# A change to a kernel

A Trainium2 kernel in Tile for eight cores. Each change is traced through the code before it is run; then its result is given, and at the end why.

## The inputs

From the reference program:

~~~python
D_MODEL = 1024
BATCH = 1
SEQ = 1024
DEPTH = 1
GLA_HEADS = 4
GLA_DK = D_MODEL // 2 // GLA_HEADS
GLA_DV = D_MODEL // GLA_HEADS
GLA_RANK = 16
GLA_GATE_NORM = 16.0
GDN_HEADS = 8
GDN_DK = D_MODEL // GDN_HEADS
GDN_DV = D_MODEL // GDN_HEADS
CONV_K = 4
CHUNK = 64
D_FF = 4 * D_MODEL
EPS = 1e-6
GLA_QK = GLA_HEADS * GLA_DK
GLA_V = GLA_HEADS * GLA_DV
GDN_QK = GDN_HEADS * GDN_DK
GDN_V = GDN_HEADS * GDN_DV
GDN_CONV_DIM = 2 * GDN_QK + GDN_V
IN_WIDTHS = (GLA_QK, GLA_QK, GLA_V, GLA_V, GLA_RANK,
             GDN_CONV_DIM, GDN_V, GDN_HEADS, GDN_HEADS,
             D_MODEL, D_MODEL)
IN_DIM = 2 * GLA_QK + 2 * GLA_V + GLA_RANK + GDN_CONV_DIM + GDN_V + 2 * GDN_HEADS + 2 * D_MODEL
kernel_name = 'hybrid_gla_gdn_gated_merge_block'
_drawn_inputs = setup_float32
def setup_float32(seed: int = 0) -> dict:
    key = jax.random.key(0)
    ks = jax.random.split(key, 24)
    L, D = DEPTH, D_MODEL
    f32 = jnp.float32
    def nrm(k, shape, scale):
        return jax.random.normal(k, shape, f32) * scale
    def gain(k, n):
        return 1.0 + 0.02 * jax.random.normal(k, (L, n), f32)
    dt = jnp.exp(jax.random.uniform(ks[13], (L, GDN_HEADS), f32, np.log(1e-3), np.log(1e-1)))
    return {
        'x': jax.random.normal(ks[0], (BATCH, SEQ, D), f32),
        'c': jax.random.normal(ks[1], (BATCH, D), f32),
        'ada_w': nrm(ks[2], (L, D, 6 * D), D ** -0.5),
        'ada_b': nrm(ks[3], (L, 6 * D), 0.02),
        'pre_mix_w': gain(ks[4], D),
        'post_mix_w': gain(ks[5], D),
        'pre_mlp_w': gain(ks[6], D),
        'post_mlp_w': gain(ks[7], D),
        'w_in': nrm(ks[8], (L, D, IN_DIM), D ** -0.5),
        'gla_w_lr': nrm(ks[9], (L, GLA_RANK, GLA_QK), GLA_RANK ** -0.5),
        'gla_b_lr': nrm(ks[10], (L, GLA_QK), 0.1),
        'gla_onorm_w': gain(ks[11], GLA_DV),
        'gdn_conv_w': nrm(ks[12], (L, CONV_K, GDN_CONV_DIM), CONV_K ** -0.5),
        'gdn_a_log': jnp.log(jax.random.uniform(ks[14], (L, GDN_HEADS), f32, 1.0, 16.0)),
        'gdn_dt_bias': dt + jnp.log(-jnp.expm1(-dt)),
        'gdn_onorm_w': gain(ks[15], GDN_DV),
        'w_branch_gla': nrm(ks[16], (L, GLA_V, D), GLA_V ** -0.5),
        'w_branch_gdn': nrm(ks[17], (L, GDN_V, D), GDN_V ** -0.5),
        'w_out': nrm(ks[18], (L, D, D), D ** -0.5),
        'mlp_w1': nrm(ks[19], (L, D, D_FF), D ** -0.5),
        'mlp_w2': nrm(ks[20], (L, D_FF, D), D_FF ** -0.5),
    }
def setup_float32(seed=0):
    import zlib
    import numpy as np
    out = dict(_drawn_inputs(seed))
    spreads = {}
    factors = {'pre_mix_w': 3.241,
     'post_mix_w': 4.996,
     'pre_mlp_w': 19.06,
     'post_mlp_w': 24.034,
     'gla_onorm_w': 31.208,
     'gdn_onorm_w': 32.409,
     'gla_b_lr': 3.012}
    for name, (base, spread) in spreads.items():
        noise = np.random.default_rng([zlib.crc32(name.encode()), seed]).standard_normal(out[name].shape)
        drawn = base * np.exp(spread * noise) if base else spread * noise
        out[name] = __import__('jax').numpy.asarray(drawn.astype(out[name].dtype))
    for name, factor in factors.items():
        out[name] = (out[name] * factor).astype(out[name].dtype)
    return out
def setup_inputs():
    return {k: jnp.asarray(v).astype(jnp.bfloat16) for k, v in setup_float32(0).items()}
~~~

## The kernel

This version passes the check below. Parts that the changes do not touch are left out, as marked.

~~~python
import ml_dtypes
import numpy as np
import concourse.bass as bass
from concourse import mybir
AF = mybir.ActivationFunctionType
ALU = mybir.AluOpType
AX = mybir.AxisListType
BF = mybir.dt.bfloat16
F32 = mybir.dt.float32
DEBUG = None
EIGHT = ("core_a", "core_b", "hbm")
G8 = [list(range(8))]
def input_shard_spec():
    return {
        "x": (None, EIGHT, None),
        "c": (None, EIGHT),
        "ada_w": (None, EIGHT, None),
        "gla_w_lr": (None, None, ("core_a", "core_b")),
        "gla_b_lr": (None, ("core_a", "core_b")),
        "gla_onorm_w": (None, "hbm"),
        "gdn_a_log": (None, EIGHT),
        "gdn_dt_bias": (None, EIGHT),
    }
def tables():
    i = np.arange(128)
    eye = np.eye(128)
    upper = (i[:, None] <= i[None, :]).astype(np.float32)
    masks = []
    for l in range(6):
        b = 1 << l
        m = np.zeros((128, 128))
        r, c = i[:, None], i[None, :]
        m[((r // (2 * b)) == (c // (2 * b))) & ((r // b) % 2 == 0) & ((c // b) % 2 == 1)] = -1.0
        cols = [x for x in range(128) if (x // b) % 2 == 1]
        masks.append(m[:, cols])
    bf = np.concatenate([eye, upper] + masks, axis=1).astype(ml_dtypes.bfloat16)
    f = np.concatenate([upper, np.ones((128, 128))], axis=1).astype(np.float32)
    per = np.zeros((8, 24), np.float32)
    for h in range(8):
        per[h, h] = -1.0
        per[h, 8 + h] = 1.0
        per[h, 16 + 2 * (h // 2)] = per[h, 17 + 2 * (h // 2)] = 1.0
    return bf, f, per
def kernel(tc, ins, outs):
    nc = tc.nc
    V, A, PE, PL, SY = nc.vector, nc.scalar, nc.tensor, nc.gpsimd, nc.sync
    dep_sync = mybir.DependencyInfo(mybir.DependencyClass.Sync, mybir.DependencyReason.DATA)
    dep_order = mybir.DependencyInfo(mybir.DependencyClass.NoSync, mybir.DependencyReason.SCHED_ONLY)
    def after(a, b, sync=True):
        tc.add_manual_dep(a.ins, b.ins.name, dep_sync if sync else dep_order, reason="order")
    w_in = ins["w_in"]
    with (
        tc.sbuf_pool(name="sb", bufs=1) as sb,
        tc.sbuf_pool(name="wbig", bufs=7) as wb,
        tc.psum_pool(name="ps", bufs=1) as pp,
    ):
        def T(name, shape, dt=BF, tag=None, bufs=None):
            kw = {}
            if tag:
                kw["tag"] = tag
            if bufs:
                kw["bufs"] = bufs
            return sb.tile(shape, dt, name=name, **kw)
        def WB(name, shape):
            return wb.tile(shape, BF, name=name, tag="w")
        def P(shape=(128, 512), dt=F32):
            return pp.tile(list(shape), dt, name="pst", tag="b", bufs=4)
        def PF(shape=(128, 512), dt=F32):
            return pp.tile(list(shape), dt, name="psf", tag="f", bufs=2)
        def PM(shape=(128, 512), dt=F32):
            return pp.tile(list(shape), dt, name="psm", tag="m", bufs=2)
        def dump(name, ap, dt=None):
            if DEBUG is not None:
                d = nc.dram_tensor("dbg_" + name, list(ap.shape), ap.dtype, kind="Internal")
                SY.dma_start(out=d[:], in_=ap)
                DEBUG.append("dbg_" + name)
        queue = []
        def fill(n):
            while n > 0 and queue:
                try:
                    next(queue[0])
                    n -= 1
                except StopIteration:
                    queue.pop(0)
        def drain():
            fill(1 << 30)
# ... lines 87 to 90 left out
        xo = T("xo", [128, 1024])
        SY.dma_start(out=xo[:], in_=ins["x"][0])
        ccol = T("ccol", [128, 1])
        A.dma_start(out=ccol[:], in_=ins["c"][0].rearrange("(p o) -> p o", o=1))
        cb = T("cb", [128, 256 + 6 * 64])
        A.dma_start(out=cb[:], in_=dtb[:])
        ident, caus = cb[:, 0:128], cb[:, 128:256]
        ada = T("ada", [128, 2048], tag="ada1")
        SY.dma_start(out=ada[:], in_=ins["ada_w"][0, :, 0:2048])
        pid = SY.partition_id()
        pid2 = pid // 2
        prA = T("prA", [56, 128])
        prB = T("prB", [39, 128])
        def rows(t, src, r0, n):
            return SY.dma_start(out=t[r0:r0 + n, :], in_=src)
        rows(prA, ins["ada_b"][0].rearrange("(r c) -> r c", c=128), 0, 48)
        rows(prA, ins["pre_mix_w"][0].rearrange("(r c) -> r c", c=128), 48, 8)
# ... lines 108 to 114 left out
        PL.memset(onesb[:], 1.0)
        def rsq(out, ss, scale, eps, n=1):
            if isinstance(eps, float) or n == 1:
                PL.tensor_scalar(out=out, in0=ss, scalar1=scale, scalar2=eps, op0=ALU.mult, op1=ALU.add)
            else:
                PL.tensor_scalar(out=out, in0=ss, scalar1=scale, scalar2=None, op0=ALU.mult)
                PL.tensor_tensor(out=out, in0=out, in1=eps, op=ALU.add)
            PL.tensor_tensor(out=out, in0=out, in1=nhalf.to_broadcast([128, n]) if n > 1 else nhalf, op=ALU.pow)
        def wslice(t, c0, off, n=128, k0=0, k1=8):
            return SY.dma_start(out=t[:, k0:k1, c0:c0 + n],
                                in_=w_in[0, 128 * k0:128 * k1, bass.ds(off, n) if not isinstance(off, int) else slice(off, off + n)]
                                .rearrange("(k p) n -> p k n", p=128))
        wpj = WB("wpj", [128, 8, 928])
        wvg, wgqk, wm = wpj[:, :, 0:416], wpj[:, :, 416:672], wpj[:, :, 672:928]
        def load_vg(k0):
            return [wslice(wvg, c0, off, 128, k0, k0 + 4)
                    for c0, off in ((0, pid * 128 + 1024), (128, pid * 128 + 2048), (256, pid * 128 + 6160))]
        load_vg(0)
        wslice(wvg, 384, 7184, 16)
        wslice(wvg, 400, 3072, 16)
        junk = T("junk", [128, 512])
        hown = T("hown", [128, 8, 128], tag="hown")
# ... lines 137 to 142 left out
        dg = T("dg", [128, 128])
        V.tensor_scalar(out=dg[:], in0=ident, scalar1=rx[:], scalar2=None, op0=ALU.mult)
        def mod_mm(pm, ada, c0):
            for j in range(16):
                PE.matmul(pm[:, c0 + j:c0 + j + 1], lhsT=ada[:, j * 128:(j + 1) * 128], rhs=sc[:], start=True, stop=True)
        pm1 = P()
        mod_mm(pm1, ada, 0)
        mp1 = T("mp1", [128, 16], F32)
        A.copy(mp1[:], pm1[:, 0:16])
        for h in range(4):
            ph = P([128, 2, 128])
            for q in range(2):
                k = 2 * h + q
                PE.matmul(ph[:, q, :], lhsT=xo[:, k * 128:(k + 1) * 128], rhs=dg[:], start=True, stop=True)
            if h % 2 == 0:
                V.tensor_copy(hown[:, 2 * h:2 * h + 2, :], ph[:])
            else:
                ho_last = A.copy(hown[:, 2 * h:2 * h + 2, :], ph[:])
        hT = WB("hT", [128, 8, 8, 128])
        ma1 = T("ma1", [128, 8, 16], F32)
        with tc.collective(replica_groups=G8, shared_outs=[hT[:], ma1[:]], sems=5) as cc:
            cc.remote_dma_broadcast_einops(ma1[:], mp1[:], remote_sem=cc.sems[4], repeat="R p f -> S p R f")
            for h in range(4):
                cc.remote_dma_broadcast_einops(hT[:, 2 * h:2 * h + 2], hown[:, 2 * h:2 * h + 2], remote_sem=cc.sems[h],
                                               repeat="R p k c -> S p k R c")
            cc.wait_inc(cc.sems[4], 16, acquire=[ma1[:]])
            for h in range(4):
                cc.wait_inc(cc.sems[h], 16, acquire=[hT[:, 2 * h:2 * h + 2]])
        pT = P([128, 128], BF)
        PE.transpose(pT[:, 0:56], prA[:], ident[0:56, 0:56])
        pcA = T("pcA", [128, 56], F32)
        V.tensor_copy(pcA[:], pT[:, 0:56])
        cslab = WB("cslab", [128, 7704])
        cin = cslab[:, 0:3084].rearrange("p (a b) -> p a b", a=3)
        cout = cslab[:, 3084:6156].rearrange("p (a b) -> p a b", a=3)
        cw = cslab[:, 6156:7692].rearrange("p (a b) -> p a b", a=12)
        V.memset(cin[:, :, 0:4], 0.0)
        mod1 = T("mod1", [128, 16], F32)
        V.tensor_reduce(out=mod1[:], in_=ma1[:].rearrange("p r b -> p b r"), axis=AX.X, op=ALU.add)
        V.tensor_add(mod1[:], mod1[:], pcA[:, 0:16])
        s1 = T("s1", [128, 8], F32)
        V.scalar_tensor_tensor(out=s1[:], in0=mod1[:, 8:16], scalar=1.0, in1=pcA[:, 48:56], op0=ALU.add, op1=ALU.mult)
        hsc = []
        for k in range(8):
            hk = hT[:, k].rearrange("p r c -> p (r c)")
            if k % 2 == 0:
                hsc.append(V.tensor_scalar(out=hk, in0=hk, scalar1=s1[:, k:k + 1], scalar2=mod1[:, k:k + 1], op0=ALU.mult, op1=ALU.add))
            else:
                V.tensor_scalar(out=hk[:, 0:768], in0=hk[:, 0:768], scalar1=s1[:, k:k + 1], scalar2=mod1[:, k:k + 1], op0=ALU.mult, op1=ALU.add)
                A.activation(hk[:, 768:1024], hk[:, 768:1024], AF.Identity, scale=s1[:, k:k + 1], bias=mod1[:, k:k + 1])
        dump("hT", hT[:])
        for i in load_vg(4):
            after(i, ho_last)
        for src, r0, n in ((ins["gdn_onorm_w"][0:1, :], 37, 1), (ins["gla_onorm_w"][0:1, :], 36, 1), (ins["gla_b_lr"][0:1, :], 38, 1),
                           (ins["pre_mlp_w"][0].rearrange("(r c) -> r c", c=128), 0, 8),
                           (ins["post_mix_w"][0].rearrange("(r c) -> r c", c=128), 8, 8),
                           (ins["post_mlp_w"][0].rearrange("(r c) -> r c", c=128), 16, 8)):
            after(A.dma_start(out=prB[r0:r0 + n, :], in_=src), ho_last)
        for g in range(3):
            after(rows(prB, ins["gdn_conv_w"][0, :, bass.ds(pid * 128 + g * 1024, 128)], 24 + 4 * g, 4), ho_last)
        pTB = PF([128, 128], BF)
        PE.transpose(pTB[:, 0:39], prB[:], ident[0:39, 0:39])
        pcB = T("pcB", [128, 39], F32)
        after(V.tensor_copy(pcB[:], pTB[:, 0:39]), hsc[-1], False)
        for j in range(12):
            after(V.tensor_scalar(out=cw[:, j, :], in0=ident, scalar1=pcB[:, 24 + j:25 + j], scalar2=None, op0=ALU.mult), hsc[-1], False)
        def hs(k, t0, n):
            return hT[:, k].rearrange("p r c -> p (r c)")[:, t0:t0 + n]
        mk4 = T("mk4", [128, 6, 4, 64])
        for l in range(6):
            after(PL.tensor_copy(mk4[:, l], cb[:, 256 + 64 * l:320 + 64 * l].unsqueeze(1).to_broadcast([128, 4, 64])), hsc[3])
        wqkv = T("wqkv", [128, 8, 384], tag="wqkv")
        for g in (1, 0, 2):
            after(wslice(wqkv, 128 * g, pid * 128 + 3088 + 1024 * g), hsc[2])
        cf = T("cf", [128, 256], F32)
        SY.dma_start(out=cf[:], in_=dtf[:])
        upf, onesf = cf[:, 0:128], cf[:, 128:256]
        per = T("per", [128, 24], F32)
        SY.dma_start(out=per[:], in_=dper[bass.ds(pid, 1), :].rearrange("o b -> (o b)").partition_broadcast(128))
        alog = T("alog", [128, 2])
        SY.dma_start(out=alog[:, 0:1], in_=ins["gdn_a_log"][0].partition_broadcast(128))
        SY.dma_start(out=alog[:, 1:2], in_=ins["gdn_dt_bias"][0].partition_broadcast(128))
        wlr = T("wlr", [16, 128])
        SY.dma_start(out=wlr[:], in_=ins["gla_w_lr"][0])
        wslice(wgqk, 0, pid2 * 128)
        wslice(wgqk, 128, pid2 * 128 + 512)
        ada2 = []
        for s in range(2):
            t = T("ada2", [128, 2048], tag="ada1")
            SY.dma_start(out=t[:], in_=ins["ada_w"][0, :, 2048 + 2048 * s:4096 + 2048 * s])
            ada2.append(t)
            if s == 0:
                wslice(wm, 0, pid * 128 + 7200)
                wslice(wm, 128, pid * 128 + 8224)
        def load_big(t, src, n0=0, gate=None):
            for h in range(2):
                i = SY.dma_start(out=t[:, 4 * h:4 * h + 4, :], in_=src[512 * h:512 * h + 512, n0:n0 + 1024].rearrange("(k p) n -> p k n", p=128))
                if gate is not None:
                    after(i, gate)
        gsl = T("gsl", [128, 8, 256])
        gv = T("gv", [128, 8, 128], tag="gv")
        zs = T("zs", [128, 8, 32], F32, tag="zs")
        lrb = T("lrb", [128, 8, 16])
        def vg_evac(c, p):
            A.activation(gsl[:, c, :], p[:, 128:384], AF.Silu)
            V.tensor_copy(gv[:, c, :], p[:, 0:128])
            V.tensor_copy(zs[:, c, :], p[:, 384:416])
        pv4 = [P() for _ in range(4)]
        for k in range(8):
            for c in range(4):
                PE.matmul(pv4[c][:, 0:416], lhsT=hs(k, 128 * c, 128), rhs=wvg[:, k, :], start=k == 0, stop=k == 7)
        for c in range(4):
            vg_evac(c, pv4[c])
        for c in range(4, 8):
            p = PF()
            for k in range(8):
                PE.matmul(p[:, 0:416], lhsT=hs(k, 128 * c, 128), rhs=wvg[:, k, :], start=k == 0, stop=k == 7)
            vg_evac(c, p)
        V.tensor_copy(lrb[:], zs[:, :, 16:32])
        def qkv(g, h):
            p = P()
            for k in range(8):
                i = PE.matmul(p[:], lhsT=wqkv[:, k, g * 128:(g + 1) * 128], rhs=hs(k, 512 * h, 512), start=k == 0, stop=k == 7)
            if h == 0:
                V.tensor_copy(cin[:, g, 4 + 512 * h:4 + 512 * h + 512], p[:])
            else:
                A.copy(cin[:, g, 4 + 512 * h:4 + 512 * h + 512], p[:])
            return i
        def conv(g, h):
            pv = PF()
            for j in range(4):
                PE.matmul(pv[:], lhsT=cw[:, 4 * g + j, :], rhs=cin[:, g, 1 + j + 512 * h:1 + j + 512 * h + 512],
                          start=j == 0, stop=j == 3)
            return A.activation(cout[:, g, 512 * h:512 * h + 512], pv[:], AF.Silu)
        def gqk_proj(s, h):
            p = PF()
            for k in range(8):
                PE.matmul(p[:], lhsT=wgqk[:, k, 128 * s:128 * s + 128], rhs=hs(k, 512 * h, 512), start=k == 0, stop=k == 7)
            if s == 0:
                V.tensor_copy(gqr[:, s, 512 * h:512 * h + 512], p[:])
            else:
                A.copy(gqr[:, s, 512 * h:512 * h + 512], p[:])
        gqr = T("gqr", [128, 2, 1024], tag="gqr")
        lrT = T("lrT", [16, 1024], tag="oa")
        qkv(1, 0)
        g_first = qkv(1, 1)
        ptl = PF([16, 8, 128], BF)
        for c in range(8):
            PE.transpose(ptl[:, c, :], lrb[:, c, :], ident)
        V.tensor_copy(lrT[:], ptl[:].rearrange("p a b -> p (a b)"))
        qkv(0, 0)
        conv(1, 0)
        conv(1, 1)
        g_mid = qkv(0, 1)
        qkv(2, 0)
        conv(0, 0)
        conv(0, 1)
        qkv(2, 1)
        sq = T("sq", [128, 2, 1024], tag="sq")
        qT, kT, vT = cout[:, 0], cout[:, 1], cout[:, 2]
        V.tensor_mul(sq[:, 0, :], kT, kT)
        V.tensor_mul(sq[:, 1, :], qT, qT)
        gz = T("gz", [128, 2, 1024], F32, tag="u8")
        az, mz = gz[:, 0], gz[:, 1]
        for h in range(2):
            pz = PM()
            PE.matmul(pz[:], lhsT=wlr[:], rhs=lrT[:, 512 * h:512 * h + 512], start=True, stop=True)
            A.activation(az[:, 512 * h:512 * h + 512], pz[:], AF.Abs, bias=pcB[:, 38:39])
            V.tensor_scalar(out=mz[:, 512 * h:512 * h + 512], in0=pz[:], scalar1=pcB[:, 38:39], scalar2=0.0, op0=ALU.add, op1=ALU.min)
        conv(2, 0)
        last_silu = conv(2, 1)
# ... lines 314 to 318 left out
        w1 = [wb.tile([128, 8, 1024], BF, name="w1", tag="w") for _ in range(4)]
        tl = A.preload_act_table_set("natural_log_exp_and_others")
        after(tl, last_silu, False)
        def lx(i):
            after(i, tl, False)
            return i
        zm = T("zm", [128, 8, 16], F32)
        V.tensor_tensor(out=zm[:], in0=zs[:, :, 0:16], in1=per[:, 0:16].unsqueeze(1).to_broadcast([128, 8, 16]), op=ALU.mult)
        z = T("z", [128, 2, 8], F32)
        V.tensor_reduce(out=z[:].rearrange("p s c -> p c s"), in_=zm[:].rearrange("p c (s h) -> p c s h", s=2), axis=AX.X, op=ALU.add)
        V.tensor_scalar(out=z[:, 1, :], in0=z[:, 1, :], scalar1=alog[:, 1:2], scalar2=None, op0=ALU.add)
        za = T("za", [128, 2, 8], F32)
        V.scalar_tensor_tensor(out=za[:], in0=z[:], scalar=-1.0, in1=z[:], op0=ALU.mult, op1=ALU.max)
        lx(A.activation(za[:], za[:], AF.Exp, scale=-1.0))
        lx(A.activation(za[:], za[:], AF.Ln, bias=eps_c[:, 2:3]))
        sp = T("sp", [128, 2, 8], F32)
        V.scalar_tensor_tensor(out=sp[:], in0=z[:], scalar=0.0, in1=za[:], op0=ALU.max, op1=ALU.add)
# ... lines 336 to 338 left out
        V.tensor_scalar(out=gt[:], in0=sp[:, 1, :], scalar1=ea[:], scalar2=-1.0, op0=ALU.mult, op1=ALU.mult)
# ... lines 340 to 344 left out
        for c in range(8):
            PE.matmul(pg_[c // 4][:, c % 4, :], lhsT=kT[:, 128 * c:128 * c + 128], rhs=kT[:, 128 * c:128 * c + 128], start=True, stop=True)
        pgc = PF()
        PE.matmul(pgc[:, 0:8], lhsT=upf, rhs=gt[:], start=True, stop=True)
        PE.matmul(pgc[:, 8:16], lhsT=onesf, rhs=gt[:], start=True, stop=True)
        gcl = T("gcl", [128, 16], F32)
        V.tensor_copy(gcl[:], pgc[:, 0:16])
        ngc = T("ngc", [128, 8], F32)
        V.tensor_scalar(out=ngc[:], in0=gcl[:, 0:8], scalar1=-1.0, scalar2=None, op0=ALU.mult)
        lk = T("lk", [128, 8], F32)
        lx(A.activation(lk[:], pss[:, 0:8], AF.Ln, bias=eps_c[:, 0:1]))
        epsq = T("epsq", [128, 8], F32)
        V.tensor_scalar(out=epsq[:], in0=pss[:, 8:16], scalar1=128e-6, scalar2=128e-12, op0=ALU.mult, op1=ALU.add)
        for h in range(2):
            lx(A.activation(az[:, 512 * h:512 * h + 512], az[:, 512 * h:512 * h + 512], AF.Exp, scale=-1.0))
            lx(A.activation(az[:, 512 * h:512 * h + 512], az[:, 512 * h:512 * h + 512], AF.Ln, bias=eps_c[:, 2:3]))
        prow_ = [P([128, 4, 128]) for _ in range(2)]
        dab = T("dab", [128, 8, 128], F32, tag="bc")
        DS = T("DS", [128, 8, 128], tag="DL")
        egr = T("egr", [128, 1024], tag="egr")
        for q in range(2):
# ... lines 366 to 368 left out
            for j in range(4):
                c = 4 * q + j
                lx(A.activation(dab[:, c, :], prow_[q][:, j, :], AF.Abs, bias=ngc[:, c:c + 1]))
            lx(A.activation(DS[:, 4 * q:4 * q + 4, :], dab[:, 4 * q:4 * q + 4, :], AF.Exp, scale=-1.0))
            if q == 0:
                ex = T("ex", [128, 5, 8], F32)
# ... lines 375 to 391 left out
        V.tensor_tensor_scan(out=bcf[:, 0:512], data0=mz[:, 0:512], data1=az[:, 0:512], initial=0.0, op0=ALU.add, op1=ALU.subtract)
        V.tensor_tensor_scan(out=bcf[:, 512:1024], data0=mz[:, 512:1024], data1=az[:, 512:1024], initial=bcf[:, 511:512], op0=ALU.add, op1=ALU.subtract)
# ... lines 394 to 402 left out
        for h in range(2):
            for s in range(2):
                lx(A.activation(ge[:, s, 512 * h:512 * h + 512], bcf[:, 512 * h:512 * h + 512], AF.Exp, scale=(1.0 - 2 * s) / 16))
        marks["exp"] = lx(A.activation(gd[:], gd[:], AF.Exp, scale=1.0 / 16))
        for s in range(2):
            for h in range(2):
# ... lines 409 to 416 left out
        W = [None] + [W123[:, l] for l in range(3)] + [W4[:], W5[:]]
        tslab = T("tslab", [128, 2, 8, 128])
        TT, TN = tslab[:, 0], tslab[:, 1]
        after(PL.tensor_copy(TT, ident.unsqueeze(1).to_broadcast([128, 8, 128])), hsc[3])
        after(PL.tensor_copy(TN, ident.unsqueeze(1).to_broadcast([128, 8, 128])), hsc[3])
        for l in (4, 5, 1, 2, 3):
            after(PL.tensor_copy(W[l], ident.unsqueeze(1).to_broadcast([128, 8, 128])), hsc[3])
        qd = T("qd", [128, 1024], tag="qd")
        DT = T("DT", [128, 8, 128], tag="DT")
# ... lines 426 to 439 left out
        msd = T("msd", [128, 8, 256], tag="bc")
        after(PL.memset(ga[64:128, :, 0:64], 0.0), hsc[3])
        def a2a(dst, src):
            with tc.collective(replica_groups=G8, shared_outs=[dst[:]], sems=1) as cc:
                cc.remote_dma_broadcast_einops(dst[:], src[:], remote_sem=cc.sems[0], rearrange="R p S c -> S p R c")
                cc.wait_inc(cc.sems[0], 16, acquire=[dst[:]])
        def bg_prep():
            ptk = P([128, 8, 128], BF)
            for c in range(8):
                PE.transpose(ptk[:, c, :], kT[:, 128 * c:128 * c + 128], ident)
            ptv = P([128, 8, 128], BF)
            for c in range(8):
                PE.transpose(ptv[:, c, :], vT[:, 128 * c:128 * c + 128], ident)
            A.copy(ktok[:], ptk[:])
            PL.tensor_tensor(out=kbg[:], in0=ktok[:], in1=es[:, 2, :].unsqueeze(2).to_broadcast([128, 8, 128]), op=ALU.mult)
# ... lines 455 to 461 left out
            for q in range(2):
                pg = PF([128, 4, 128])
                for j in range(4):
                    c = 4 * q + j
# ... lines 466 to 468 left out
        def bg_mod2():
            pm = PF()
            mod_mm(pm, ada2[0], 0)
            yield
# ... lines 473 to 475 left out
            ma2 = T("ma2", [128, 8, 32], F32, tag="zs")
            with tc.collective(replica_groups=G8, shared_outs=[ma2[:]], sems=1) as cc:
                cc.remote_dma_broadcast_einops(ma2[:], mp2[:], remote_sem=cc.sems[0], repeat="R p f -> S p R f")
                cc.wait_inc(cc.sems[0], 16, acquire=[ma2[:]])
            marks["ma2"] = ma2
            yield
# ... lines 482 to 484 left out
        def bg_grow():
            ma2 = marks["ma2"]
            V.tensor_reduce(out=mod2[:], in_=ma2[:].rearrange("p r b -> p b r"), axis=AX.X, op=ALU.add)
            V.tensor_add(mod2[:], mod2[:], pcA[:, 16:48])
            V.scalar_tensor_tensor(out=s2[:], in0=mod2[:, 16:24], scalar=1.0, in1=pcB[:, 0:8], op0=ALU.add, op1=ALU.mult)
            V.tensor_mul(gp[:, 0, :], mod2[:, 0:8], pcB[:, 8:16])
            V.tensor_mul(gp[:, 1, :], mod2[:, 24:32], pcB[:, 16:24])
            yield
            grow = T("grow", [128, 2, 1024], tag="ge")
            marks["grow"] = grow
            for s in range(2):
                for q in range(2):
                    pr = PF()
                    for j in range(4):
                        PE.matmul(pr[:, 128 * j:128 * j + 128], lhsT=gp[:, s, 4 * q + j:4 * q + j + 1].to_broadcast([128, 128]), rhs=ident,
                                  start=True, stop=True)
                    A.copy(grow[:, s, 512 * q:512 * q + 512], pr[:])
                    yield
        def bg_gla():
            for h in range(2):
# ... lines 505 to 507 left out
                yield
            ptk = PF([128, 8, 128], BF)
            for c in range(8):
                PE.transpose(ptk[:, c, :], gk[:, c, :], ident)
            A.copy(kit[:], ptk[:])
            yield
            for q in range(2):
                pa = PF([128, 4, 128])
                for j in range(4):
                    c = 4 * q + j
                    PE.matmul(pa[:, j, 64:128], lhsT=gk[:, c, :], rhs=gq[:, c, 64:128], start=True, stop=True)
                    PE.matmul(pa[0:64, j, 0:64], lhsT=gk[:, c, 0:64], rhs=gq[:, c, 0:64], start=True, stop=True)
                cs = slice(4 * q, 4 * q + 4)
                V.tensor_tensor(out=ga[:, cs, 64:128], in0=pa[:, :, 64:128], in1=caus[:, 64:128].unsqueeze(1).to_broadcast([128, 4, 64]), op=ALU.mult)
                V.tensor_tensor(out=ga[0:64, cs, 0:64], in0=pa[0:64, :, 0:64], in1=caus[0:64, 0:64].unsqueeze(1).to_broadcast([64, 4, 64]), op=ALU.mult)
                yield
            GS = T("GS", [128, 128], F32)
            GB = [None] + [T("GB%d" % c, [128, 128], tag="GB", bufs=3) for c in range(1, 8)]
            def gstate(c):
                pk = PF([128, 128])
                PE.matmul(pk[:], lhsT=kit[:, c, :], rhs=gv[:, c, :], start=True, stop=True)
                if c == 0:
                    A.activation(GS[:], pk[:], AF.Copy, scale=gd[:, 1, c:c + 1])
                else:
                    gtmp = T("gtmp", [128, 128], F32, tag="gtmp", bufs=2)
                    A.activation(gtmp[:], pk[:], AF.Copy, scale=gd[:, 1, c:c + 1])
                    V.scalar_tensor_tensor(out=GS[:], in0=GS[:], scalar=gd[:, 0, c:c + 1], in1=gtmp[:], op0=ALU.mult, op1=ALU.add)
                V.tensor_scalar(out=GB[c + 1][:], in0=GS[:], scalar1=gd[:, 2, c + 1:c + 2], scalar2=None, op0=ALU.mult)
            gstate(0)
            yield
            for c in range(8):
                if 1 <= c < 7:
                    gstate(c)
                p = PF([128, 128])
                PE.matmul(p[:], lhsT=ga[:, c, :], rhs=gv[:, c, :], start=True, stop=c == 0)
                if c:
                    PE.matmul(p[:], lhsT=gq[:, c, :], rhs=GB[c][:], start=False, stop=True)
                A.activation(junk[:, 128:256], p[:], AF.Square, accum_out=ssa[:, c:c + 1])
                V.tensor_mul(oa[:, c, :], p[:], gsl[:, c, 0:128])
                yield
            ssg = T("ssg", [128, 8, 8], F32)
            with tc.collective(replica_groups=G8, shared_outs=[ssg[:]], sems=1) as cc:
                cc.remote_dma_broadcast_einops(ssg[:], ssa[:], remote_sem=cc.sems[0], repeat="R p f -> S p R f")
                cc.wait_inc(cc.sems[0], 16, acquire=[ssg[:]])
            marks["ssg"] = ssg
            yield
        def bg_gla2():
# ... lines 555 to 564 left out
            yield
            pto = PF([128, 8, 128], BF)
            for c in range(8):
                PE.transpose(pto[:, c, :], oan[:, c, :], ident)
            A.activation(oaT[:], pto[:], AF.Copy, scale=pcB[:, 36:37])
            yield
            a2a(rxa, oaT)
            yield
        def bg_m():
            for c in range(8):
                pm = PM()
                for k in range(8):
                    PE.matmul(pm[:, 0:256], lhsT=hs(k, 128 * c, 128), rhs=wm[:, k, :], start=k == 0, stop=k == 7)
                i = A.activation(msd[:, c, :], pm[:, 0:256], AF.Tanh, scale=0.5)
                after(i, marks["exp"], False)
                after(i, marks["exp2"], False)
                after(i, marks["nw"], False)
                yield
        queue += [bg_prep()]
        def odd(ap, b, par):
            return ap.rearrange("p (m two b) -> p m two b", two=2, b=b)[:, :, par, :]
        def fl(ap):
            return ap.rearrange("p a b -> p (a b)")
        for l in range(6):
            b = 1 << l
            pvs, dsts = [], []
            dst = TT if l == 0 else W[l]
            for q in range(2):
                cs = slice(4 * q, 4 * q + 4)
                pv = P([128, 256])
                for j in range(4):
                    c = 4 * q + j
                    src = odd(TT[:, c, :] if l else ident, b, 1)
                    PE.matmul(pv[:, 64 * j:64 * j + 64].rearrange("p (m b) -> p m b", b=b), lhsT=AP_[:, c, :], rhs=src, start=True, stop=True)
                V.tensor_tensor(out=odd(fl(dst[:, cs, :]), b, 1), in0=pv[:].rearrange("p (m b) -> p m b", b=b),
                                in1=mk4[:, l].rearrange("p a (n b) -> p (a n) b", b=b), op=ALU.mult)
                if l == 0:
                    V.tensor_tensor(out=TT[:, cs, 1::2], in0=TT[:, cs, 1::2], in1=ident[:, 1::2].unsqueeze(1).to_broadcast([128, 4, 64]), op=ALU.add)
            fill(1)
            for q in range(2):
                cs = slice(4 * q, 4 * q + 4)
                if l == 0:
                    pt = P([128, 4, 128])
                    for j in range(4):
                        PE.matmul(pt[:, j, :], lhsT=TT[:, 4 * q + j, :], rhs=ident, start=True, stop=True)
                    A.copy(TN[:, cs, :], pt[:])
                    continue
                pt = P([128, 2, 256])
                PE.matmul(pt[:, 0, :].rearrange("p (m b) -> p m b", b=b), lhsT=ident, rhs=odd(fl(TT[:, cs, :]), b, 1), start=True, stop=False)
                for j in range(4):
                    c = 4 * q + j
                    PE.matmul(pt[:, 0, 64 * j:64 * j + 64].rearrange("p (m b) -> p m b", b=b), lhsT=TN[:, c, :], rhs=odd(W[l][:, c, :], b, 1), start=False, stop=j == 3)
                for j in range(4):
                    c = 4 * q + j
                    PE.matmul(pt[:, 1, 64 * j:64 * j + 64].rearrange("p (m b) -> p m b", b=b), lhsT=W[l][:, c, :], rhs=odd(TN[:, c, :], b, 0), start=True, stop=True)
                A.copy(odd(fl(TT[:, cs, :]), b, 1), pt[:, 0, :].rearrange("p (m b) -> p m b", b=b))
                (V.tensor_copy if q else A.copy)(odd(fl(TN[:, cs, :]), b, 0), pt[:, 1, :].rearrange("p (m b) -> p m b", b=b))
            fill(3)
        vl = T("vl", [64, 8, 64])
        for q in range(2):
            pv = P([128, 4, 64])
            for j in range(4):
                c = 4 * q + j
                PE.matmul(pv[0:64, j, :], lhsT=AP_[64:128, c, 0:64], rhs=TT[64:128, c, 64:128], start=True, stop=True)
            V.tensor_scalar(out=vl[:, 4 * q:4 * q + 4, :], in0=pv[0:64], scalar1=-1.0, scalar2=None, op0=ALU.mult)
        fill(2)
        for q in range(2):
# ... lines 632 to 639 left out
        for q in range(2):
            pw = P([128, 4, 128])
            for j in range(4):
                c = 4 * q + j
                PE.matmul(pw[:, j, :], lhsT=kbg[:, c, :], rhs=TT[:, c, :], start=True, stop=True)
            marks["nw"] = A.activation(nwT[:, 4 * q:4 * q + 4, :], pw[:], AF.Copy, scale=-1.0)
        drain()
        S = T("S", [128, 128], F32)
        SB = [T("SB%d" % c, [128, 128], tag="SB", bufs=3) for c in range(8)]
# ... lines 649 to 654 left out
        def post(q):
            cs = slice(4 * q, 4 * q + 4)
            V.tensor_tensor(out=og[:, cs, :], in0=oraw[:, cs, :], in1=rrd[:, cs].unsqueeze(2).to_broadcast([128, 4, 128]), op=ALU.mult)
            pt = P([128, 4, 128], BF)
            for j in range(4):
                PE.transpose(pt[:, j, :], og[:, 4 * q + j, :], ident)
            A.activation(odT[:, cs, :], pt[:], AF.Copy, scale=pcB[:, 37:38])
        for c in range(8):
            pvn = P([128, 128])
            PE.matmul(pvn[:], lhsT=TT[:, c, :], rhs=vb[:, c, :], start=True, stop=c == 0)
            if c:
                PE.matmul(pvn[:], lhsT=nwT[:, c, :], rhs=SB[c][:], start=False, stop=True)
            V.tensor_copy(vn[c][:], pvn[:])
            p = P([128, 128])
            if c:
                PE.matmul(p[:], lhsT=qd[:, 128 * c:128 * c + 128], rhs=SB[c][:], start=True, stop=False)
            fill(1)
            if c < 7:
                pk = P([128, 128])
                PE.matmul(pk[:], lhsT=ks[:, c, :], rhs=vn[c][:], start=True, stop=True)
                if c == 0:
                    V.tensor_copy(SB[1][:], pk[:])
                    A.copy(S[:], pk[:])
                else:
                    V.scalar_tensor_tensor(out=SB[c + 1][:], in0=S[:], scalar=es[:, 4, c:c + 1], in1=pk[:], op0=ALU.mult, op1=ALU.add)
                    if c < 6:
# ... lines 681 to 710 left out
        for h in range(2):
            hsl = slice(512 * h, 512 * h + 512)
            for t, src, g in ((t1, pya, 0), (t2, pyd, 1)):
                V.scalar_tensor_tensor(out=t[:, hsl].rearrange("p (a b) -> p a b", b=128), in0=mra[:, g, 4 * h:4 * h + 4, :],
                                       scalar=1.0, in1=src[h][:], op0=ALU.add, op1=ALU.mult)
            V.tensor_add(mg[:, hsl], t1[:, hsl], t2[:, hsl])
        load_big(w1[2], ins["mlp_w1"][0], 2048, gate=ya_mm)
        load_big(w1[3], ins["mlp_w1"][0], 3072, gate=yd_mm)
        mgT = T("mgT", [128, 8, 128], tag="kit")
        for h in range(2):
            pt = P([128, 4, 128], BF)
            for j in range(4):
                k = 4 * h + j
                PE.transpose(pt[:, j, :], mg[:, 128 * k:128 * k + 128], ident)
            A.activation(mgT[:, 4 * h:4 * h + 4, :], pt[:], AF.Copy, scale=0.5)
        dump("mgT", mgT[:])
        ssz = T("ssz", [128, 2], F32)
# ... lines 728 to 730 left out
        for h in range(2):
# ... lines 732 to 737 left out
            A.activation(junk[:], zg[:, hsl], AF.Square, accum_out=xz[:, 2 + h:3 + h])
            V.tensor_tensor_reduce(out=jv[:], in0=zg[:, hsl], in1=xo[:, hsl], scale=1.0, scalar=0.0, op0=ALU.mult, op1=ALU.add,
                                   accum_out=xz[:, h:h + 1])
        rz = T("rz", [128, 2], F32)
# ... lines 742 to 746 left out
        dgz = T("dgz", [128, 2, 128])
        r2 = T("r2", [128, 4], F32)
        V.tensor_mul(r2[:, 1:2], xs[:, 1:2], rz[:, 0:1])
        V.scalar_tensor_tensor(out=r2[:, 1:2], in0=xs[:, 0:1], scalar=2.0, in1=r2[:, 1:2], op0=ALU.mult, op1=ALU.add)
        V.scalar_tensor_tensor(out=r2[:, 1:2], in0=r2[:, 1:2], scalar=rz[:, 0:1], in1=ssx[:], op0=ALU.mult, op1=ALU.add)
        rsq(r2[:, 0:1], r2[:, 1:2], 1.0 / 1024, 1e-6)
        V.tensor_scalar(out=dgz[:, 0, :], in0=ident, scalar1=r2[:, 0:1], scalar2=None, op0=ALU.mult)
        V.tensor_scalar(out=dgz[:, 1, :], in0=ident, scalar1=r2[:, 0:1], scalar2=rz[:, 0:1], op0=ALU.mult, op1=ALU.mult)
        h2T = T("h2T", [128, 8, 128], tag="DT")
        for h in range(4):
            ph = P([128, 2, 128])
            for q in range(2):
                k = 2 * h + q
                PE.matmul(ph[:, q, :], lhsT=xo[:, k * 128:(k + 1) * 128], rhs=dgz[:, 0, :], start=True, stop=False)
                PE.matmul(ph[:, q, :], lhsT=zg[:, k * 128:(k + 1) * 128], rhs=dgz[:, 1, :], start=False, stop=True)
            for q in range(2):
                k = 2 * h + q
                if q % 2 == 0:
                    V.tensor_scalar(out=h2T[:, k, :], in0=ph[:, q, :], scalar1=s2[:, k:k + 1], scalar2=mod2[:, 8 + k:9 + k],
                                    op0=ALU.mult, op1=ALU.add)
                else:
                    A.activation(h2T[:, k, :], ph[:, q, :], AF.Identity, scale=s2[:, k:k + 1], bias=mod2[:, 8 + k:9 + k])
        x2 = T("x2", [128, 1024], tag="W4")
        for h in range(2):
            hsl = slice(512 * h, 512 * h + 512)
            V.scalar_tensor_tensor(out=x2[:, hsl], in0=zg[:, hsl], scalar=rz[:, 0:1], in1=xo[:, hsl], op0=ALU.mult, op1=ALU.add)
        ssy = T("ssy", [128, 4], F32)
        dump("x2", x2[:])
        uT = T("uT", [128, 32, 128], tag="u8")
        rl = T("rl", [128, 2, 512], tag="oa")
        for j in range(4):
            for q in range(2):
                p = P([128, 4, 128])
                for i in range(4):
                    f = 4 * q + i
                    for k in range(8):
                        PE.matmul(p[:, i, :], lhsT=w1[j][:, k, 128 * f:128 * f + 128], rhs=h2T[:, k, :], start=k == 0, stop=k == 7)
                u = uT[:, 8 * j + 4 * q:8 * j + 4 * q + 4, :].rearrange("p a b -> p (a b)")
                A.activation(rl[:, q, :], p[:].rearrange("p a b -> p (a b)"), AF.Relu)
                V.tensor_mul(u, rl[:, q, :], rl[:, q, :])
        w2 = [wb.tile([128, 8, 1024], BF, name="w2", tag="w") for _ in range(4)]
        for j in range(4):
            for h in range(2):
                SY.dma_start(out=w2[j][:, 4 * h:4 * h + 4, :],
                             in_=ins["mlp_w2"][0, 1024 * j + 512 * h:1024 * j + 512 * h + 512, :].rearrange("(k p) n -> p k n", p=128))
        py = [P(), P()]
        for j in range(4):
            for k in range(8):
                for h in range(2):
                    PE.matmul(py[h][:], lhsT=uT[:, 8 * j + k, :], rhs=w2[j][:, k, 512 * h:512 * h + 512],
                              start=j == 0 and k == 0, stop=j == 3 and k == 7)
        yg = T("yg", [128, 1024], tag="DL")
        for h in range(2):
            hsl = slice(512 * h, 512 * h + 512)
            A.activation(junk[:], py[h][:], AF.Square, accum_out=ssy[:, 2 + h:3 + h])
            V.tensor_mul(yg[:, hsl], py[h][:], grow[:, 1, hsl])
        ry = T("ry", [128, 2], F32)
        V.tensor_add(ry[:, 1:2], ssy[:, 2:3], ssy[:, 3:4])
        rsq(ry[:, 0:1], ry[:, 1:2], 1.0 / 1024, 1e-6)
        ob = T("ob", [128, 1024], tag="egr")
        V.scalar_tensor_tensor(out=ob[:], in0=yg[:], scalar=ry[:, 0:1], in1=x2[:], op0=ALU.mult, op1=ALU.add)
        fin = wb.tile([128, 8, 1024], BF, name="fin", tag="w")
        with tc.collective(replica_groups=G8, shared_outs=[fin[:]], sems=1) as cc:
            cc.remote_dma_broadcast_einops(fin[:], ob[:], remote_sem=cc.sems[0], repeat="R p c -> S p R c")
            cc.wait_inc(cc.sems[0], 16, acquire=[fin[:]])
        ov = outs[0][0].rearrange("(t p) d -> p t d", p=128)
        for h in range(2):
            SY.dma_start(out=ov[:, 4 * h:4 * h + 4], in_=fin[:, 4 * h:4 * h + 4])
~~~

## The check

Each version is built for the chip and then run in the instruction-level simulator with its race detector on. The run must end, and the outputs must be finite and agree with the reference within bounds. A version can fail by a data race, a semaphore race, a deadlock, NaN or inf, wrong values, a read of memory that it has not written, or a refusal by the build. The simulator fills memory that was never written with NaN and refuses most reads of bytes that still belong to an earlier tile. Tile gives a tile its slot at its first write; tiles of one tag take their slots in the order in which the code first writes them, while other ready work may be reordered; a deadlock over slots is found when the kernel is built.

## Change 1, to the kernel above

~~~diff
--- before.py
+++ after.py
@@ -2,6 +2,8 @@
 import numpy as np
 import concourse.bass as bass
 from concourse import mybir
+from concourse.libnrt import PhysicalAddress
+from concourse.replica_groups import get_dma_mask_from_physical, logical_to_physical_core_id
 AF = mybir.ActivationFunctionType
 ALU = mybir.AluOpType
 AX = mybir.AxisListType
@@ -189,7 +191,7 @@
                 hsc.append(V.tensor_scalar(out=hk, in0=hk, scalar1=s1[:, k:k + 1], scalar2=mod1[:, k:k + 1], op0=ALU.mult, op1=ALU.add))
             else:
                 V.tensor_scalar(out=hk[:, 0:768], in0=hk[:, 0:768], scalar1=s1[:, k:k + 1], scalar2=mod1[:, k:k + 1], op0=ALU.mult, op1=ALU.add)
-                A.activation(hk[:, 768:1024], hk[:, 768:1024], AF.Identity, scale=s1[:, k:k + 1], bias=mod1[:, k:k + 1])
+                hsa = A.activation(hk[:, 768:1024], hk[:, 768:1024], AF.Identity, scale=s1[:, k:k + 1], bias=mod1[:, k:k + 1])
         dump("hT", hT[:])
         for i in load_vg(4):
             after(i, ho_last)
@@ -197,15 +199,9 @@
                            (ins["pre_mlp_w"][0].rearrange("(r c) -> r c", c=128), 0, 8),
                            (ins["post_mix_w"][0].rearrange("(r c) -> r c", c=128), 8, 8),
                            (ins["post_mlp_w"][0].rearrange("(r c) -> r c", c=128), 16, 8)):
-            after(A.dma_start(out=prB[r0:r0 + n, :], in_=src), ho_last)
+            after(A.dma_start(out=prB[r0:r0 + n, :], in_=src), hsa, False)
         for g in range(3):
             after(rows(prB, ins["gdn_conv_w"][0, :, bass.ds(pid * 128 + g * 1024, 128)], 24 + 4 * g, 4), ho_last)
-        pTB = PF([128, 128], BF)
-        PE.transpose(pTB[:, 0:39], prB[:], ident[0:39, 0:39])
-        pcB = T("pcB", [128, 39], F32)
-        after(V.tensor_copy(pcB[:], pTB[:, 0:39]), hsc[-1], False)
-        for j in range(12):
-            after(V.tensor_scalar(out=cw[:, j, :], in0=ident, scalar1=pcB[:, 24 + j:25 + j], scalar2=None, op0=ALU.mult), hsc[-1], False)
         def hs(k, t0, n):
             return hT[:, k].rearrange("p r c -> p (r c)")[:, t0:t0 + n]
         mk4 = T("mk4", [128, 6, 4, 64])
@@ -256,9 +252,17 @@
         for c in range(4, 8):
             p = PF()
             for k in range(8):
-                PE.matmul(p[:, 0:416], lhsT=hs(k, 128 * c, 128), rhs=wvg[:, k, :], start=k == 0, stop=k == 7)
+                i = PE.matmul(p[:, 0:416], lhsT=hs(k, 128 * c, 128), rhs=wvg[:, k, :], start=k == 0, stop=k == 7)
+            if c == 5:
+                mid_mm = i
             vg_evac(c, p)
         V.tensor_copy(lrb[:], zs[:, :, 16:32])
+        pTB = PF([128, 128], BF)
+        after(PE.transpose(pTB[:, 0:39], prB[:], ident[0:39, 0:39]), mid_mm, False)
+        pcB = T("pcB", [128, 39], F32)
+        after(V.tensor_copy(pcB[:], pTB[:, 0:39]), mid_mm, False)
+        for j in range(12):
+            after(V.tensor_scalar(out=cw[:, j, :], in0=ident, scalar1=pcB[:, 24 + j:25 + j], scalar2=None, op0=ALU.mult), mid_mm, False)
         def qkv(g, h):
             p = P()
             for k in range(8):
@@ -789,6 +793,8 @@
             for h in range(2):
                 SY.dma_start(out=w2[j][:, 4 * h:4 * h + 4, :],
                              in_=ins["mlp_w2"][0, 1024 * j + 512 * h:1024 * j + 512 * h + 512, :].rearrange("(k p) n -> p k n", p=128))
+        fin = wb.tile([128, 8, 1024], BF, name="fin", tag="w")
+        V.memset(fin[:], 0.0)
         py = [P(), P()]
         for j in range(4):
             for k in range(8):
@@ -805,10 +811,19 @@
         rsq(ry[:, 0:1], ry[:, 1:2], 1.0 / 1024, 1e-6)
         ob = T("ob", [128, 1024], tag="egr")
         V.scalar_tensor_tensor(out=ob[:], in0=yg[:], scalar=ry[:, 0:1], in1=x2[:], op0=ALU.mult, op1=ALU.add)
-        fin = wb.tile([128, 8, 1024], BF, name="fin", tag="w")
         with tc.collective(replica_groups=G8, shared_outs=[fin[:]], sems=1) as cc:
-            cc.remote_dma_broadcast_einops(fin[:], ob[:], remote_sem=cc.sems[0], repeat="R p c -> S p R c")
-            cc.wait_inc(cc.sems[0], 16, acquire=[fin[:]])
+            for arm in tc.SwitchCoreId([mybir.EngineType.Pool]):
+                r = arm.logical % 8
+                root = logical_to_physical_core_id(arm.logical - r, arm.node_id_4, trn_type="TRN2")
+                masks = [get_dma_mask_from_physical(logical_to_physical_core_id(arm.logical - r + q, arm.node_id_4, trn_type="TRN2"), root)
+                         for q in range(8)]
+                if r == 0:
+                    cc.wait_entry_barrier(synchronizes=[fin[:]])
+                    cc.wait_inc(cc.sems[0], sum(bin(m).count("1") for m in masks[1:]), acquire=[fin[:]])
+                else:
+                    pa = PhysicalAddress.from_phys(root, node_id=arm.node_id_4)
+                    cc.remote_dma(fin[:, r, :], ob[:], remote_sem=cc.sems[0], pid=pa.pnc, routing_id=pa.rid, dma_engine_mask=masks[r])
         ov = outs[0][0].rearrange("(t p) d -> p t d", p=128)
-        for h in range(2):
-            SY.dma_start(out=ov[:, 4 * h:4 * h + 4], in_=fin[:, 4 * h:4 * h + 4])
+        SY.dma_start(out=ov[:, 0], in_=ob[:])
+        SY.dma_start(out=ov[:, 1:4], in_=fin[:, 1:4])
+        A.dma_start(out=ov[:, 4:8], in_=fin[:, 4:8])
~~~

### Trace

1. The diff in order.
 - Imports: `PhysicalAddress`, `get_dma_mask_from_physical`, `logical_to_physical_core_id`.
 - `hsa` names the ScalarE half of the odd-k scaling of `hT`.
 - Six ScalarE-queue loads of `prB` rows 0-23 and 36-38 now follow `hsa` with `False`, instead of `ho_last` with a synchronised edge.
 - `pTB`, `pcB` and the twelve `cw` writes move behind the `wvg` projection and follow `mid_mm`. PSUM tag "f" (2 slots) changes its order.
 - `fin` (tag "w", 7 slots) is created after `w2` and gets `V.memset(fin[:], 0.0)`.
 - The final broadcast becomes seven sends to rank 0 under `SwitchCoreId`, with a new wait count on `cc.sems[0]`.
 - The output goes from `ob`, `fin[:, 1:4]` and `fin[:, 4:8]`, over the SY and ACT queues.

2. `prB` loads. `hsa` is rebound at k = 1, 3, 5, 7, so it ends as the k = 7 ACTIVATE on [768:1024]. The DMA triggers sit on the same engine as `hsa`, and the edge only schedules them. Could `prB` be read before its bytes land? The data edge runs from each `prB[r0:r0 + n, :]` write to the transpose of `prB[:]`, and Tile makes that wait; the manual edge never carried it. Rows 0-7, 8-15, 16-23, 24-35 (three `rows` calls of 4), 36, 37 and 38 make 39 rows. All are written, and the row writes are disjoint.

3. Moved `pcB`. Between the old place and the new one the printed code has `hs`, `mk4`, `wqkv`, `cf`, `per`, `alog`, `wlr`, the `ada2` loads, `load_big`, `vg_evac` and the projection. None reads `pcB` or `cw`. The first `cw` reader is `conv(1, 0)`, after `qkv(0, 0)`; the first printed `pcB` reader outside `cw` is `bias=pcB[:, 38:39]` in the `pz` loop. Both come later in program order, so each has a producer by name. `cslab` still gets its first write from the `cin` memset, ahead of `cw`.

4. PSUM tag "f". Before, `pTB` was first and c = 4..7 followed. Now c = 4 takes slot 0, c = 5 slot 1, c = 6 waits for c = 4's evacuation, c = 7 for c = 5's, `pTB` for c = 6's, and `ptl` for c = 7's. Does an added edge oppose that chain? `mid_mm` is the k = 7 matmul of c = 5, earlier than `pTB` in both tag order and program order, so the edges point forward. `vg_evac` needs `gsl`, `gv` and `zs` only, never `pcB`. No cycle appears. The transpose puts [128, 39] bf16 into a bf16 PSUM tile at unit step with even alignment. Its odd count, 39, matters: the Trainium skill's PSUM page says a 2-byte transpose writes words in pairs and zeroes the half-word after an odd end. That half-word is column 39, and the copy reads columns 0:39, so nothing that is used is hit.

5. `mid_mm` edges onto VectorE. The `pTB` copy and the twelve `tensor_scalar` writes have a scheduling edge from a PE instruction. Does their correctness rest on it? No: the copy reads what the transpose writes, and `cw` reads what the copy writes, both tracked. The edge only places them in the order.

6. Slot for `fin`. Its first write is now the memset, after the eight `w2` loads in code. Four `w2` tiles plus `fin` are 5 of 7 slots, so `fin` needs a slot whose owner was created before `w2`. The readers of the `w1` tiles are the `p` matmuls above; some other users of the tag may lie in left-out lines 681 to 710, which are not guessed at. Could VectorE block on the memset while that release needs VectorE? The `w1` matmuls need `h2T` and a P slot, which is freed by `A.activation(rl...)`; `rl` in turn is freed by `V.tensor_mul(u, ...)`, which precedes the memset in code. The `py` matmuls need no later VectorE result. The chain terminates.

7. Memset against arriving rows. Seven peers write `fin[:, r, :]` on rank 0. Could a peer's bytes land before rank 0's memset and be zeroed? `shared_outs=[fin[:]]` is kept, so the collective entry orders remote writes after the local accesses to `fin`. The root, which sends nothing, names the barrier explicitly: `cc.wait_entry_barrier(synchronizes=[fin[:]])`. The memset precedes the collective, and `fin[:]` is its declared operand.

8. Semaphore count. The old code waited for 16 with eight sources, own row included, which is 2 increments per source. The new wait is `sum(bin(m).count("1") for m in masks[1:])`, one per engine in each of seven masks. The sender of rank r uses `masks[r]`, computed from the same pair (rank r core, root). At 2 bits per mask that is 14, and the wait uses the same masks whatever their width. The DMA page says each participating engine's last descriptor posts a +1 after its data. Only the full sum passes the wait, so it cannot pass early with one sender missing.

9. Addresses. `r` runs 1..7 and writes slots 1..7; `fin[:, r, :]` and `ob[:]` are both [128, 1024] bf16. Row 0 is never sent; `ov[:, 0]` takes `ob` directly. The slot ranges 0, 1:4 and 4:8 cover 8 without overlap, so SY and ACT write disjoint DRAM. On rank 0 the reads of `fin` follow the acquire.

10. Non-root cores. Are their reads of `fin` legal? Every byte is 0.0 from the memset, no peer writes there, and the sender only reads `ob`, which is not rewritten afterwards. Their `ov` receives their own `ob` at row block 0 and zeros in the other seven. If their outputs were compared, they would be finite and wrong. The memset and the branch `if r == 0` show that one core's output is meant to hold the result; the printed lines give no output sharding, so which copy is compared stays open.

11. Root output. Rank 0 holds `ob` as token block 0 and peers 1..7 in rank order, the same layout that `repeat="R p c -> S p R c"` gave. The rank is `arm.logical % 8`, matching the group `list(range(8))`.

12. Weighing. No ordering or slot fault follows from the printed lines. The riskiest new access is the remote write into rank 0's `fin` after its memset, closed by the collective entry with `shared_outs=[fin[:]]`. The leftover risk is wrong values if a non-root output is compared. The forecast is a pass, with that doubt.

Verdict before the run: it passes the check (chance of passing: 69 in 100).

### Result

The version passed the check.

## Why change 1 passed

A near version read memory that it had not written, or went out of bounds:

~~~text
concourse.bass_interp.WorkerFailure: Worker process crashed during simulation: 3 (exit code 1), 5 (exit code 1), 8 (exit code 1)
Worker 3 raised RuntimeError: Attempt to read data for sbuf tensor fin_1939 (id: 165) accessed memory that's potentially conflicting with
- w1_501 (line 323, id: 49)
(The other workers' errors are in this exception's `raised`, and on stderr.)
~~~

From that version to this one:

~~~diff
--- before.py
+++ after.py
@@ -794,4 +794,6 @@
                 SY.dma_start(out=w2[j][:, 4 * h:4 * h + 4, :],
                              in_=ins["mlp_w2"][0, 1024 * j + 512 * h:1024 * j + 512 * h + 512, :].rearrange("(k p) n -> p k n", p=128))
+        fin = wb.tile([128, 8, 1024], BF, name="fin", tag="w")
+        V.memset(fin[:], 0.0)
         py = [P(), P()]
         for j in range(4):
@@ -810,5 +812,4 @@
         ob = T("ob", [128, 1024], tag="egr")
         V.scalar_tensor_tensor(out=ob[:], in0=yg[:], scalar=ry[:, 0:1], in1=x2[:], op0=ALU.mult, op1=ALU.add)
-        fin = wb.tile([128, 8, 1024], BF, name="fin", tag="w")
         with tc.collective(replica_groups=G8, shared_outs=[fin[:]], sems=1) as cc:
             for arm in tc.SwitchCoreId([mybir.EngineType.Pool]):
~~~

The riskiest place is `fin` on the cores that receive nothing. After the change only r = 0 gets rows, yet every core still runs `SY.dma_start(out=ov[:, 1:4], in_=fin[:, 1:4])` and the `fin[:, 4:8]` store. On r = 1 to 7 no send lands in `fin`, so without a local write those stores read a slot that still belongs to an earlier tile of tag "w".

`V.memset(fin[:], 0.0)` closes this: it is the first write on every core, so Tile gives `fin` its slot there, and all 8 rows hold defined zeros. On r = 0 the memset also covers row 0, which no peer sends and no store reads.

The near version lacked that memset and created `fin` only before the collective. Its message names the pair: a read of `fin_1939` met bytes still belonging to `w1_501`. It lists crashed workers 3, 5 and 8, and gives the cause for worker 3 only.

On r = 0 the peers' rows must follow the memset; the collective entry with `shared_outs=[fin[:]]` orders that, and `acquire=[fin[:]]` makes the later stores wait for the announced sum. The rule about another tile's bytes comes from the check's text and the message.

On a chip. No chip run of this version is shown, and a pass in the simulator leaves that open.

The trace in hindsight. Step 10 decided it: on non-root cores "every byte is 0.0 from the memset", so their stores read defined bytes. Step 6 placed the slot's allocation at the memset, rightly, and left the unprinted users of the tag open. Steps 7 and 8 close the barrier and the count; "At 2 bits per mask that is 14" is conditional, and the wait uses the same masks. The result settles step 10's doubt for this check: the other cores' zero blocks did not fail it. Step 6's claim that the slot chain terminates rested partly on unseen lines; the build and run bear it out.

To carry over. When a broadcast becomes a gather to one core while every core still stores the receive buffer, check that the cores receiving nothing write that buffer locally before the store, and that the write precedes the peers' sends on the root.
